# A change to a kernel

A Trainium2 kernel in raw Bass. Each change is traced through the code before it is run; then its result is given, and at the end why.

## The inputs

From the reference program:

~~~python
D_MODEL = 1024
BATCH = 1
SEQ = 512
DEPTH = 1
DEC_BATCH = 8
DEC_SEQ = 1
PAST_LEN = 2048
PAGE_SIZE = 128
DA_HEADS = D_MODEL // 256
DA_QK = 64
DA_V = 2 * DA_QK
DA_QCOLS = DA_HEADS * 2 * DA_QK
DA_COLS = 2 * DA_QCOLS + DA_HEADS * DA_V
DA_SCALE = DA_QK ** -0.5
RW_DIM = D_MODEL // 2
RW_HEAD = 64
RW_HEADS = RW_DIM // RW_HEAD
RW_W_LORA = 64
RW_A_LORA = 64
RW_G_LORA = 128
RW_PROJ = 3 * RW_DIM + RW_W_LORA + RW_A_LORA + RW_G_LORA
RW_GN_EPS = 64e-5
IN_COLS = DA_COLS + RW_PROJ
MIX_WIDTH = DA_HEADS * DA_V + RW_DIM
D_FF = ((8 * D_MODEL // 3 + 127) // 128) * 128
ROPE_THETA = 10000.0
QBLOCK = 128
ALPHA = (2 * DEPTH) ** 0.25
BETA = (8 * DEPTH) ** -0.25
LN_EPS = 1e-5
NEG = -1e30
kernel_name = 'hymba_diffattn_rwkv7_macaron_deepnorm_step'
~~~

The reference program's inputs, by name, type and shape:

~~~text
x_prompt: float32 [1, 512, 1024]
x_sample: float32 [8, 1, 1024]
cache_k: float32 [1, 160, 128, 4, 128]
cache_v: float32 [1, 160, 128, 4, 128]
state_wkv: float32 [1, 8, 8, 64, 64]
state_shift: float32 [1, 8, 1, 1792]
page_table: int32 [8, 16]
ffa_w_gu: float32 [1, 1024, 5632]
ffa_w_down: float32 [1, 2816, 1024]
ffb_w_gu: float32 [1, 1024, 5632]
ffb_w_down: float32 [1, 2816, 1024]
ln1_g: float32 [1, 1024]
ln1_b: float32 [1, 1024]
ln2_g: float32 [1, 1024]
ln2_b: float32 [1, 1024]
ln3_g: float32 [1, 1024]
ln3_b: float32 [1, 1024]
w_in: float32 [1, 1024, 3328]
w_out: float32 [1, 1024, 1024]
da_lq1: float32 [1, 64]
da_lk1: float32 [1, 64]
da_lq2: float32 [1, 64]
da_lk2: float32 [1, 64]
da_subln_g: float32 [1, 128]
rw_mu: float32 [1, 1792]
rw_w0: float32 [1, 512]
rw_w2: float32 [1, 64, 512]
rw_a0: float32 [1, 512]
rw_a2: float32 [1, 64, 512]
rw_g2: float32 [1, 128, 512]
rw_k_k: float32 [1, 512]
rw_k_a: float32 [1, 512]
rw_r_k: float32 [1, 8, 64]
rw_lnx_g: float32 [1, 512]
rw_lnx_b: float32 [1, 512]
~~~

## The kernel

This version passes the check below. Parts that the changes do not touch are left out, as marked.

~~~python
import math
import numpy as np
import concourse.bass as bass
from concourse import mybir
from contextlib import ExitStack
P = 128
D_MODEL, SEQ, DEC = 1024, 512, 8
TOK = SEQ + DEC
HALF = TOK // 2
DC = D_MODEL // P
D_FF = 2816
FC = D_FF // P
# ... lines 13 to 44 left out
class Product:
    def __init__(self, body, times, before=None):
        self.body, self.times = body, times
# ... lines 48 to 54 left out
        self.slabs = 2 * len(body)
# ... lines 56 to 61 left out
    def slab(self, i, k):
        return i * self.slabs + (2 * self.block0 + k)
    def slot(self, k):
        return (2 * self.block0 + k) % 4
    def set_uses(self, i, k):
        s = self.body[k // 2][2][k % 2]
        begun = sum(blk[3] for blk in self.body[:k // 2 + 1] if s in blk[2])
        return i * self.used[s] + (self.used0[s] + begun - 1)
PAIR_BODY = [(0, DC, (0, 1), True, True), (0, DC, (2, 3), True, True)]
IN_BODY = [(0, DC, (0, 1), True, True), (0, DC, (0, 1), True, True)]
DOWN_BODY = [(sum(DOWN_K[:r]), DOWN_K[r], sets, r == 0, r == 3) for sets in ((0, 1), (2, 3)) for r in range(4)]
def wait_from_one(eng, sem, value):
    if not isinstance(value, int) or value > 0:
        eng.wait_ge(sem, value)
def layer(nc, x_in, gu_a, down_a, w_in, w_out, gu_b, down_b, consts, vecs, lams, lora, g2,
# ... lines 77 to 85 left out
    outp = Product(PAIR_BODY[::-1], 2, inp_tail)
# ... lines 87 to 91 left out
    with ctx:
        def sb(name, shape, dt=f32, to=ctx):
            return to.enter_context(nc.sbuf_tensor(name, shape, dt))
        def sem(name):
            return ctx.enter_context(nc.semaphore(name))
        acc = [ctx.enter_context(nc.psum_tensor(f"acc{n}", [P, 2, 512], f32)) for n in range(4)]
        trunk = ExitStack()
        XH = sb("x_hi", [P, DC, TOK], f32r, trunk)
        XL = sb("x_lo", [P, DC, TOK], f32r, trunk)
        RAW = [sb(f"weights_raw{n}", [P, DC, 2 * P], f32, trunk) for n in range(2)]
        WH = [sb(f"weights_hi{n}", [P, DC, P], f32r, trunk) for n in range(4)]
        WL = [sb(f"weights_lo{n}", [P, DC, P], f32r, trunk) for n in range(4)]
# ... lines 104 to 122 left out
        Y = sb("y_sum", [P, DC, TOK])
        SCR = sb("scratch", [P, 6, TOK])
        VEC = sb("feature_vectors", [P, NVEC])
        MEAN = sb("mean_weights", [P, P])
# ... lines 127 to 129 left out
        HH = sb("hidden_hi", [P, FC, TOK], f32r, ffn)
        HL = sb("hidden_lo", [P, FC, TOK], f32r, ffn)
# ... lines 132 to 164 left out
        GS = (SCR[:, 2, :], SCR[:, 3, :])
        GROUP_STAT = SCR[:, 5, 0:HALF]
        ZERO = SCR[:, 4, 0:P]
        sems = {}
        def g(name):
            if name not in sems:
                sems[name] = sem(name)
            return sems[name]
        raw_ready = [sem(f"raw_ready{n}") for n in range(2)]
        split_hi, split_lo, slab_used = sem("split_hi"), sem("split_lo"), sem("slab_used")
        acc_free = [sem(f"acc_free{n}") for n in range(4)]
# ... lines 176 to 178 left out
        x_hi, x_ready = sem("x_hi_done"), sem("x_ready")
        gated, hidden, h_hi, h_ready = sem("gated"), sem("hidden"), sem("h_hi"), sem("h_ready")
        y_ready = sem("y_ready")
        squared, var_done, std_done, rstd_done, scaled = (
            sem(n) for n in ("squared", "var_done", "std_done", "rstd_done", "scaled"))
        stored = sem("stored")
        proj_ready = sem("proj_ready")
        def halves(t):
            return t.rearrange("p (a n) -> p a n", a=2)
        def accv(s):
            return acc[s][:, :, 0:HALF]
        def load_weights(sp, pr, i, src):
            for b, (k0, nk, _, _, _) in enumerate(pr.body):
                wait_from_one(sp, split_lo, 2 * (pr.block(i, b) - 1))
                slot = pr.raw_slot(b)
                sp.dma_start(RAW[slot][:, 0:nk, :], src(i, b)).then_inc(raw_ready[slot], 16)
        HALVES = [RAW[0][:, 4 * n:4 * n + 4, :].rearrange("p k (a n) -> p (k a) n", n=P) for n in range(2)]
        def first_low(dve, k):
            dve.wait_ge(split_hi, k + 1)
            nc.vector.tensor_tensor(WL[k][:, :, :], HALVES[k], WH[k][:, :, :].bitcast(f32), ALU.subtract).then_inc(split_lo, 1)
        def split_high(act, pr, i, k):
            b = k // 2
            nk, slot = pr.body[b][1], pr.raw_slot(b)
            act.wait_ge(raw_ready[slot], pr.raw_count(i, b))
            wait_from_one(act, slab_used, pr.slab(i, k) - 3)
            nc.scalar.activation(WH[pr.slot(k)][:, 0:nk, :], RAW[slot][:, 0:nk, P * (k % 2):P * (k % 2) + P],
                                 ACT.Copy).then_inc(split_hi, 1)
        def split_low(dve, pr, i, k):
            b = k // 2
            nk, slot = pr.body[b][1], pr.raw_slot(b)
# ... lines 209 to 215 stand in the diff
            if begins:
# ... lines 217 to 222 stand in the diff
                    for a in range(2):
                        mm = nc.tensor.matmul(acc[s][:, a, 0:HALF], w[slot][:, t, :],
                                              x[:, k0 + t, HALF * a:HALF * a + HALF],
# ... lines 226 to 233 stand in the diff
                s, slot = sets[b % 2], pr.slot(b)
                if k not in seen:
                    seen[k] = 0
                    pe.wait_ge(split_lo, pr.slab(i, b) + 1)
                    wait_from_one(pe, acc_free[s], pr.set_uses(i, b))
                if t not in order:
                    order.append(t)
                    pe.wait_ge(ready[0], ready[1] + len(order))
                seen[k] += 1
                for m, (w, x) in enumerate(((WH, hi), (WH, lo), (WL, hi))):
                    for a in range(2):
                        mm = nc.tensor.matmul(acc[s][:, a, 0:HALF], w[slot][:, t, :], x[:, t, HALF * a:HALF * a + HALF],
                                              start=seen[k] == 1 and m == 0, stop=seen[k] == nk and m == 2)
                if seen[k] == nk:
                    mm.then_inc(slab_used, 1)
        def woven(count, order, alone):
            shared = [(k, t) for t in order[:-alone] for k in range(count)]
            return shared + [(k, t) for k in range(count) for t in order[-alone:]]
        def multiply(pe, pr, i, hi, lo, ready=None, order=None):
            for k in range(pr.slabs):
                multiply_slab(pe, pr, i, k, hi, lo, ready, order)
        def gate_up_scalar(act, pr, u, i, ahead, ahead_i):
            for k in range(4):
                split_high(act, ahead, ahead_i, k)
                if k < 2:
                    act.wait_ge(slab_used, pr.slab(i - 1, k) + 1)
                    wait_from_one(act, hidden, 2 * (i - 2) + k + 1 + u * FC)
                    nc.scalar.activation(halves(SCR[:, k, :]), accv(k), ACT.Silu).then_inc(acc_free[k], 1)
                if k >= 2:
                    act.wait_ge(hidden, 2 * (i - 1) + k - 1 + u * FC)
                    nc.scalar.activation(HH[:, bass.ds(2 * (i - 1) + k - 2, 1), :], SCR[:, k:k + 1, :],
                                         ACT.Copy).then_inc(h_hi, 1)
        def gate_up_vector(dve, pr, u, i, ahead, ahead_i):
            for k in range(4):
                split_low(dve, ahead, ahead_i, k)
                if k >= 2:
                    c = 2 * (i - 1) + k - 2
                    dve.wait_ge(acc_free[k - 2], pr.set_uses(i - 1, k - 2) + 1)
                    dve.wait_ge(slab_used, pr.slab(i - 1, k) + 1)
                    dve.tensor_tensor(halves(SCR[:, k, :]), halves(SCR[:, k - 2, :]), accv(k),
                                      ALU.mult).then_inc(hidden, 1)
                    dve.wait_ge(h_hi, c + 1 + u * FC)
                    dve.tensor_tensor(HL[:, bass.ds(c, 1), :], SCR[:, k:k + 1, :],
                                      HH[:, bass.ds(c, 1), :].bitcast(f32), ALU.subtract).then_inc(acc_free[k], 1)
        def residual(dve, pr, i, k, c, coef):
            s = pr.body[k // 2][2][k % 2]
            dve.wait_ge(slab_used, pr.slab(i, k) + 1)
            chunk = halves(Y[:, bass.ds(c, 1), :].rearrange("p a n -> p (a n)"))
            xh = halves(XH[:, bass.ds(c, 1), :].rearrange("p a n -> p (a n)").bitcast(f32))
            xl = halves(XL[:, bass.ds(c, 1), :].rearrange("p a n -> p (a n)").bitcast(f32))
            nc.vector.scalar_tensor_tensor(out=chunk, in0=xh, scalar=coef, in1=accv(s), op0=ALU.mult,
                                           op1=ALU.add).then_inc(acc_free[s], 1)
            dve.wait_ge(acc_free[s], pr.set_uses(i, k) + 1)
            nc.vector.scalar_tensor_tensor(out=chunk, in0=xl, scalar=coef, in1=chunk, op0=ALU.mult,
                                           op1=ALU.add).then_inc(y_ready, 1)
        NORMED = (dn_a, outp, dn_b)
        def set_of(n, s):
            return (s + 2) % 4 if n == 1 else s
        QUART = TOK // 4
        def last_slab(n, c):
            return c - 4 if n == 1 else (6, 7, 14, 15)[c - 4]
# ... lines 295 to 300 stand in the diff
            else:
                eng.wait_ge(acc_free[last_set(n, c)], NORMED[n].set_uses(1, last_slab(n, c)) + 1)
        def folded(m):
            return SCR[:, 1, QUART * m:QUART * m + QUART]
        def folded_mean_tensor(out, x, start, stop):
            for q in range(4):
                mm = nc.tensor.matmul(out[32 * q:32 * q + 32, 0:QUART], MEAN[:, 0:32], x[:, QUART * q:QUART * q + QUART],
# ... lines 308 to 316 stand in the diff
            act.wait_ge(g("first_mean"), n + 1)
# ... lines 318 to 324 stand in the diff
            dve_then(dve, nc.vector.scalar_tensor_tensor(out=Y[:, c, :], in0=XH[:, c, :].bitcast(f32), scalar=coef, in1=SCR[:, 0, :],
                                                         op0=ALU.mult, op1=ALU.subtract))
            nc.vector.scalar_tensor_tensor(out=Y[:, c, :], in0=XL[:, c, :].bitcast(f32), scalar=coef, in1=Y[:, c, :],
                                           op0=ALU.mult, op1=ALU.add).then_inc(g("late_based"), 1)
        def late_centre_vector(dve, n, c):
            dve.wait_ge(slab_used, NORMED[n].slab(1, last_slab(n, c)) + 1)
            dve.wait_ge(g("late_based"), 4 * n + c - 3)
            s = last_set(n, c)
            nc.vector.tensor_tensor(halves(Y[:, c, :]), accv(s), halves(Y[:, c, :]), ALU.add).then_inc(acc_free[s], 1)
        def square_scalar(act, n, c):
            centred(act, n, c)
            if c >= 4:
                act.wait_ge(var_done, DC * n + c - 3)
            nc.scalar.activation(SCR[:, 1 + c % 4, :], Y[:, c, :], ACT.Square).then_inc(squared, 1)
        def variance_tensor(pe, n, c):
            if c == 0:
                centred(pe, n, 4)
            pe.wait_ge(squared, DC * n + c + 1)
            folded_mean_tensor(acc[set_of(n, 0)][:, 0, :], SCR[:, 1 + c % 4, :], c == 0, c == DC - 1).then_inc(var_done, 1)
        def down_tensor(pe, pr, n):
            for k in range(pr.slabs):
                if k == 6:
                    for s in (2, 3):
                        pe.wait_ge(acc_free[s], pr.used0[s])
                multiply_slab(pe, pr, 0, k, HH, HL)
# ... lines 350 to 356 stand in the diff
                    for c in range(2 * k - 20, 2 * k - 18):
# ... lines 358 to 364 stand in the diff
            for k in range(pr.slabs):
                split_high(act, pr, 1, k)
                if k == 6:
                    first_mean_scalar(act, n)
                if k in (9, 10, 11, 12):
                    square_scalar(act, n, k - 9)
                if k in (14, 15):
                    square_scalar(act, n, k - 10)
            if following:
                for k in range(3):
                    split_high(act, following, 0, k)
            square_scalar(act, n, 6)
        def down_vector(dve, pr, n, following=None):
            for k in range(4, pr.slabs):
                split_low(dve, pr, 0, k)
                if k in (10, 11):
                    residual(dve, pr, 0, k - 4, k - 10, 2 * ALPHA)
            for k in range(pr.slabs):
                split_low(dve, pr, 1, k)
                if k in (2, 3):
                    residual(dve, pr, 0, k + 12, k, 2 * ALPHA)
# ... lines 386 to 396 left out
            if following:
                for k in range(2):
                    split_low(dve, following, 0, k)
            late_centre_vector(dve, n, 6)
            if following:
                split_low(dve, following, 0, 2)
        def out_tensor(pe, pr, n, hi, lo):
# ... lines 404 to 417 stand in the diff
            first_mean_scalar(act, n)
            split_high(act, following, 0, 0)
            for c in range(4):
                square_scalar(act, n, c)
            for k in range(1, 3):
                split_high(act, following, 0, k)
            for c in range(4, 7):
# ... lines 425 to 436 stand in the diff
            for m in (2, 3):
                dve.wait_ge(g(f"lo_restored{m}"), 16)
            base_vector(dve, n, 4, coef)
            late_centre_vector(dve, n, 4)
            split_low(dve, following, 0, 1)
            base_vector(dve, n, 5, coef)
            late_centre_vector(dve, n, 5)
            base_vector(dve, n, 6, coef)
# ... lines 445 to 458 stand in the diff
                    pick = VEC[:, V_PICK + q:V_PICK + q + 1].broadcast_to([P, P])
# ... lines 460 to 482 stand in the diff
                pool.wait_ge(g("shift_out"), n + 1)
                for c in POOL_SHIFTS:
                    pool.tensor_tensor(Y[:, c, :], Y[:, c, :], SCR[:, 0, :], ALU.subtract).then_inc(g("shifted_pool"), 1)
        POOL_SHIFTS = (2, 4, 6)
# ... lines 487 to 492 stand in the diff
            act.wait_ge(g("shift_spread"), n + 1)
            nc.scalar.activation(halves(SCR[:, 0, :]), accv(set_of(n, 1)), ACT.Copy).then_inc(g("shift_out"), 1)
            for c in range(DC):
                act.wait_ge(scaled, DC * n + c + 1)
                bias = VEC[:, V_LN + (2 * n + 1) * DC + c:V_LN + (2 * n + 1) * DC + c + 1]
                nc.scalar.activation(XH[:, c, :] if following else Y[:, c, :], Y[:, c, :], ACT.Identity, bias=bias).then_inc(x_hi, 1)
# ... lines 499 to 505 stand in the diff
            nc.vector.tensor_tensor(Y[:, c, :], Y[:, c, :], SCR[:, 0, :], ALU.subtract).then_inc(g("shift_taken"), 1)
        def last_norm_vector(dve, n):
            late_centre_vector(dve, n, DC - 1)
            dve.wait_ge(g("shift_squared"), n + 1)
            dve.wait_ge(var_done, DC * n + DC)
            nc.vector.tensor_tensor(folded(1), acc[0][:, 0, 0:QUART], folded(0), ALU.subtract).then_inc(g("variance"), 1)
# ... lines 512 to 517 left out
            for c in range(DC):
# ... lines 519 to 525 left out
                nc.vector.scalar_tensor_tensor(out=halves(Y[:, c, :]), in0=halves(Y[:, c, :]), scalar=VEC[:, gain:gain + 1],
                                               in1=accv(2), op0=ALU.mult, op1=ALU.mult).then_inc(scaled, 1)
                if c in mine and mine.index(c) + 2 < len(mine):
                    shift_sub_last(dve, mine[mine.index(c) + 2])
        def shift_sub_last(dve, c):
            nc.vector.tensor_tensor(halves(Y[:, c, :]), halves(Y[:, c, :]), accv(1), ALU.subtract).then_inc(g("shift_taken"), 1)
        def norm_vector(dve, n, following=None):
            late_centre_vector(dve, n, DC - 1)
            dve.wait_ge(g("shift_squared"), n + 1)
            dve.wait_ge(var_done, DC * n + DC)
            nc.vector.tensor_tensor(folded(1), acc[set_of(n, 0)][:, 0, 0:QUART], folded(0), ALU.subtract).then_inc(g("variance"), 1)
            dve.wait_ge(std_done, n + 1)
            nc.vector.reciprocal(folded(3), folded(2)).then_inc(rstd_done, 1)
            shift_sub_vector(dve, n, 0)
            for c in range(DC):
                dve.wait_ge(g("inverse_spread") if c == 0 else g("inverse_out"), 2 * n + 1 if c == 0 else n + 1)
                dve.wait_ge(g("shift_taken"), DC * n + c + 1)
                gain = V_LN + 2 * n * DC + c
                nc.vector.scalar_tensor_tensor(out=halves(Y[:, c, :]), in0=halves(Y[:, c, :]), scalar=VEC[:, gain:gain + 1],
                                               in1=halves(SCR[:, 5, :]) if c else accv(set_of(n, 2)), op0=ALU.mult,
# ... lines 546 to 557 stand in the diff
            nc.vector.scalar_tensor_tensor(out=XL[:, c, :], in0=Y[:, c, :], scalar=VEC[:, b:b + 1],
                                           in1=XH[:, c, :].bitcast(f32), op0=ALU.add,
                                           op1=ALU.subtract).then_inc(x_ready, 1)
        def gate_up(step, eng, pr, u, following):
            step(eng, pr, u, 1, pr, 1)
            with eng.Fori(2, pr.times) as i:
                step(eng, pr, u, i, pr, i)
            step(eng, pr, u, pr.times, following, 0)
# ... lines 566 to 572 stand in the diff
                multiply(pe, pr, i, XH, XL)
        class Chain:
            def __init__(self, eng, sem):
                self.eng, self.sem, self.n = eng, sem, 0
            def __call__(self, ins):
                self.n += 1
                ins.then_inc(self.sem, 1)
                self.eng.wait_ge(self.sem, self.n)
        links = {}
        def chain(eng, name, ins):
            if name not in links:
                links[name] = Chain(eng, g(name))
            links[name](ins)
        def dve_then(dve, ins):
            chain(dve, "dve_links", ins)
# ... lines 588 to 597 left out
        def bank(n):
            return acc[n // 2][:, n % 2, :]
# ... lines 600 to 602 left out
        def projected(eng):
            for s in range(2):
                eng.wait_ge(acc_free[s], outp.used0[s])
# ... lines 606 to 610 left out
        def slab_of(j):
            if j < 4:
                return inp_head, 0, j
            return (inp, j // 4 - 1, j % 4) if j < 4 * inp.times + 4 else (inp_tail, 0, j % 4)
        def slab_set(j):
            pr, i, k = slab_of(j)
            return pr.body[k // 2][2][k % 2]
        def slab_drains(j):
            pr, i, k = slab_of(j)
            return pr.set_uses(i, k) + 1
        def projected_chunk(eng, c):
            j = CHUNK.index(c)
            eng.wait_ge(acc_free[slab_set(j)], slab_drains(j))
        def was_shifted(eng, c):
            eng.wait_ge(g("shifted"), SHIFTED.index(c) + 1)
# ... lines 626 to 629 left out
        def ring_order():
            jobs = []
            def add(name, reader, banks=1):
                jobs.append((name, reader, banks))
# ... lines 634 to 732 left out
        begun = {"pe": 0, "v": 0, "s": 0}
        def was_taken(eng, name):
            eng.wait_ge(g("bank_read_" + READER[name]), READS[name])
        def full(eng, name):
            eng.wait_ge(g("bank_full"), JOB_AT[name] + 1)
# ... lines 738 to 798 left out
        def decay_gate_scalar(act, i):
# ... lines 800 to 802 left out
            nc.scalar.activation(halves(LW), accv(2), ACT.Sigmoid, bias=pv(i, 0)).then_inc(g("decay_read"), 1)
        def rate_gate_scalar(act, i):
            act.wait_ge(g("lora_done"), 2 * i + 2)
            nc.scalar.activation(halves(AG), accv(2), ACT.Sigmoid, bias=pv(i, 1)).then_inc(g("rate_read"), 1)
        def gates_scalar(act, i, w, a):
            act.wait_ge(g("step_columns"), i)
            nc.scalar.activation(halves(LW), w, ACT.Sigmoid, bias=pv(i, 0)).then_inc(g("bank_read_s"), 1)
            nc.scalar.activation(halves(AG), a, ACT.Sigmoid, bias=pv(i, 1)).then_inc(g("bank_read_s"), 1)
# ... lines 811 to 857 left out
        def keys_inverse_vector(dve, i):
            was_taken(dve, ("keys", i))
            dve_then(dve, nc.vector.tensor_scalar(KN[:, 0:HALF], KN[:, 0:HALF], 1e-12, None, ALU.max))
            nc.vector.reciprocal(KN[:, 0:HALF], KN[:, 0:HALF]).then_inc(g("keys_inverse"), 1)
        def keys_taken_vector(dve, i):
            name = ("inv_keys", i)
            take(dve, name)
            was_read(nc.vector.scalar_tensor_tensor(out=halves(KN), in0=halves(pj(16 + i)), scalar=pv(i, 2), in1=wide(name),
# ... lines 866 to 876 left out
        def keys_vector(dve, i):
            dve.wait_ge(g("keys_normed"), i + 1)
            then = lambda ins: dve_then(dve, ins)
# ... lines 880 to 897 left out
        def swap_pair(n):
            return acc[3] if n in (0, 2, 4) else acc[2]
# ... lines 900 to 910 left out
        def rope_vector(dve, n):
# ... lines 912 to 915 left out
            nc.vector.tensor_tensor(halves(Y[:, 4, :]), swap_pair(n)[:, :, 0:HALF], halves(SIN), ALU.mult).then_inc(g("rope_sin"), 1)
# ... lines 917 to 919 left out
        def drain_scalar(act, j):
            pr, i, k = slab_of(j)
            s, c = slab_set(j), CHUNK[j]
            act.wait_ge(slab_used, pr.slab(i, k) + 1)
            if c < 12:
                nc.scalar.activation(halves(pj(c)), accv(s), ACT.Copy, scale=SCALE if c < DA_HEADS else 1.0)\
                    .then_inc(acc_free[s], 1)
            else:
                act.wait_ge(g("vectors_set"), 1)
                nc.scalar.activation(halves(pj(c)), accv(s), ACT.Copy, scale=KEPT[:, c - 12:c - 11])
                nc.scalar.activation(SHROWS[:, c - 12, :], acc[s][:, 1, HALF - DEC - 1:HALF], ACT.Copy).then_inc(g("dblock"), 1)
        def shift_vector(dve, j):
            s, c = slab_set(j), CHUNK[j]
            mu, out, raw = VEC[:, V_MU + c - 12:V_MU + c - 11], pj(c), acc[s]
            dve.wait_ge(g("dblock"), SHIFTED.index(c) + 1)
            for o, b, w in ((1, 0, HALF - 1), (HALF + 1, 1, SEQ - HALF - 1)):
                nc.vector.scalar_tensor_tensor(out=out[:, o:o + w], in0=raw[:, b, 0:w], scalar=mu, in1=out[:, o:o + w],
                                               op0=ALU.mult, op1=ALU.add)
            nc.vector.scalar_tensor_tensor(out=out[:, HALF:HALF + 1], in0=raw[:, 0, HALF - 1:HALF], scalar=mu,
                                           in1=out[:, HALF:HALF + 1], op0=ALU.mult, op1=ALU.add).then_inc(acc_free[s], 1)
            nc.vector.tensor_tensor(out[:, SEQ:TOK], out[:, SEQ:TOK], SHIFT[:, c - 12, :], ALU.add).then_inc(g("shifted"), 1)
        def vectors_vector(dve):
            then = lambda ins: dve_then(dve, ins)
# ... lines 943 to 953 left out
            dve.wait_ge(g("lam_exps"), 1)
            then(nc.vector.tensor_tensor(LAM[:, 0:1], LAM[:, 3:4], LAM[:, 2:3], ALU.subtract))
            then(nc.vector.tensor_scalar(LAM[:, 4:5], LAM[:, 0:1], -LAM_INIT, None, ALU.add))
        def input_tensor(pe):
            pe_groups = 0
            for j in range(N_IN):
# ... lines 960 to 966 stand in the diff
                    pe.wait_ge(acc_free[2], inp.used0[2])
                    pe.wait_ge(acc_free[3], inp.used0[3])
                    pe.wait_ge(g("consts_in"), 16)
                if 4 <= j < 12:
                    swap_tensor(pe, j - 4)
                if j in (12, 18):
# ... lines 973 to 982 left out
                if j in (15, 21):
                    pe.wait_ge(g("keys_squared"), j // 21 + 1)
                    pe.wait_ge(g("rate_read"), j // 21 + 1)
                    summed_tensor(acc[2], const(C_HEAD), KN).then_inc(g("keys_summed"), 1)
# ... lines 987 to 993 left out
        def input_scalar(act):
            for j in range(N_IN):
                if j + 4 < N_IN:
                    split_high(act, *slab_of(j + 4))
# ... lines 998 to 1012 left out
                if j in (15, 21):
                    act.wait_ge(g("keys_summed"), j // 21 + 1)
                    nc.scalar.activation(halves(KN), accv(2), ACT.Sqrt).then_inc(g("keys_normed"), 1)
# ... lines 1016 to 1021 left out
        def input_vector(dve):
            for j in range(N_IN):
                if j + 4 < N_IN:
                    split_low(dve, *slab_of(j + 4))
# ... lines 1026 to 1056 left out
        def page(k, n):
            slot = page_slot(k)
            if slot < RING_GROUPS:
                return PG[slot][:, n, :]
            return (PROJ[:, (0, 1, 4, 5)[n], 0:SEQ] if slot == RING_GROUPS else
# ... lines 1062 to 1118 left out
        def decode_sums_vector(dve):
            then = lambda ins: dve_then(dve, ins)
            dve.wait_ge(g("d_exp"), 2)
            dve.wait_ge(g("late_in"), 16)
            then(nc.vector.tensor_tensor(SM[:, 2:3], SM[:, 2:3], SM[:, 7:8], ALU.add))
            then(nc.vector.tensor_tensor(SM[:, 2:3], SM[:, 2:3], SM[:, 13:14], ALU.add))
            then(nc.vector.reciprocal(SM[:, 3:4], SM[:, 2:3]))
            then(nc.vector.tensor_scalar(SM[:, 4:5], late(L_SIGN + 1, 1), LAM[:, 4:5], late(L_SIGN, 1), ALU.mult, ALU.add))
            then(nc.vector.tensor_tensor(SM[:, 5:6], SM[:, 3:4], SM[:, 4:5], ALU.mult))
            then(nc.vector.tensor_scalar(CW[:, :], late(L_ROWS, 64), SM[:, 5:6], None, ALU.mult))
            nc.vector.tensor_scalar(WO[:, :], CW[:, :], SM[:, 7:8], None, ALU.mult).then_inc(g("d_columns"), 1)
# ... lines 1130 to 1135 left out
        def decode_weights_tensor(pe, r):
# ... lines 1137 to 1147 left out
            nc.tensor.matmul(bank(DECODE_BANK)[:, 0:64], MEAN[:, :], WO[:, :], start=True, stop=True).then_inc(g("own_spread"), 1)
# ... lines 1149 to 1177 left out
        def decode_own_vector(dve):
# ... lines 1179 to 1182 left out
            for s in range(2):
                ins = nc.vector.tensor_tensor(out[:, :, :, s], new[:, :, :, s], own[:, :, :, s, s], ALU.mult)
# ... lines 1185 to 1274 left out
        def attention_max_vector(dve, t, a, b):
            if logits_at(t, a, b):
                i, qt = logits_at(t, a, b)
                dve.wait_ge(g("logits"), 4 * i + qt + 1)
                nc.vector.reduce_max(small(qt, 0, 2), acc[2][:, :, 0:P * (qt + 1)], AX.X, negate=True).then_inc(g("max_neg"), 1)
# ... lines 1280 to 1563 left out
        def last_tensor(pe):
            begun = ([], {})
# ... lines 1566 to 1667 left out
        def states_out(eng, two):
            for i in two:
                eng.wait_ge(g("step_state"), i + 1)
                eng.dma_start(wkv_s_out[i, :, :], ST[i % 2][:, :]).then_inc(g("states_out"), 16)
                was_taken(eng, ("S", NCH - 1, i))
                eng.dma_start(wkv_out[i, :, :], state(i, NCH)).then_inc(g("states_out"), 16)
# ... lines 1674 to 1769 left out
        def step_out_vector(dve, i):
            name = ("step2", i)
            take(dve, name)
            ins = nc.vector.tensor_tensor(by_request(VB), by_request(one(name)), UNIT, ALU.mult)
# ... lines 1774 to 1778 left out
        def bonus_terms_vector(dve, i):
            dve.wait_ge(g("r_weighted"), i + 1)
            dve.wait_ge(g("step_read"), i + 1)
            nc.vector.scalar_tensor_tensor(out=pj(12 + i), in0=pj(12 + i), scalar=pv(i, 4), in1=pj(16 + i), op0=ALU.mult,
                                           op1=ALU.mult).then_inc(g("bonus_terms"), 1)
# ... lines 1784 to 1786 left out
        def bonus_vector(dve, i):
            name = ("bonus", i)
            take(dve, name)
            was_read(nc.vector.tensor_tensor(halves(pj(20 + i)), wide(name), halves(pj(20 + i)), ALU.mult), name)
# ... lines 1791 to 1793 left out
        def finish_vector(dve, i):
            u = i % 2
            take(dve, ("inv", i))
            was_read(nc.vector.scalar_tensor_tensor(out=halves(OT[u][:, :]), in0=halves(OT[u][:, :]), scalar=pv(i, 5),
# ... lines 1798 to 1802 left out
        def gate_vector(dve, i):
            u, name = i % 2, ("gate", i)
            dve.wait_ge(g("group_scaled"), i + 1)
            if i >= 2:
                was_taken(dve, name)
                nc.vector.tensor_tensor(Y[:, 4 + i, :], OT[u][:, :], SCR[:, i - 2, :], ALU.mult).then_inc(g("late_gated"), 1)
                return
            take(dve, name)
            was_read(nc.vector.tensor_tensor(halves(Y[:, 4 + i, :]), halves(OT[u][:, :]), wide(name), ALU.mult), name)
# ... lines 1812 to 1830 left out
        def levels_vector(dve, two, before, nxt):
            a, b = two
            for l in range(N_LEVELS):
# ... lines 1834 to 1841 left out
                for n, i in enumerate(two):
# ... lines 1843 to 1857 left out
                if l == 3:
                    step_out_vector(dve, a)
                    bonus_terms_vector(dve, a)
# ... lines 1861 to 1885 left out
        def chain_vector(dve, two, nxt):
            a, b = two
            for n in range(1, NCH):
# ... lines 1889 to 1892 left out
                        was_taken(dve, ("D", i))
                    if n == NCH - 1 and i >= 2:
                        dve.wait_ge(g("states_out"), 2 * 32)
                    was_read(nc.vector.scalar_tensor_tensor(out=state(i, n + 1), in0=one(name)[:, 0:CH], scalar=GAIN[:, i, n:n + 1],
                                                            in1=DG[i % 2][:, CH * n:CH * n + CH], op0=ALU.mult, op1=ALU.add), name)
                if nxt and n == 1:
# ... lines 1899 to 1910 stand in the diff
                            mixed_low(dve, i + 1, ML.chunks[4 + i], Y[:, 4 + i, :], MH.chunks[4 + i])
                    if n in (5, 6):
                        bonus_vector(dve, n - 3)
                    if n in (2, 3, 5, 6):
                        rms_inverse_vector(dve, (2, 3, 5, 6).index(n))
            if nxt:
# ... lines 1917 to 1937 left out
        def last_vector(dve):
            for c in range(1, DA_HEADS):
                rms_scale_vector(dve, c)
            for k in range(2):
                split_low(dve, outp, 0, k)
# ... lines 1943 to 1947 left out
            split_low(dve, outp, 0, 2)
            finish_vector(dve, 2)
            finish_vector(dve, 3)
            split_low(dve, outp, 0, 3)
# ... lines 1952 to 1955 left out
        RMS = SCR[:, 4, 0:SEQ]
        RMS_SQUARES = [SCR[:, n, 0:SEQ] for n in (2, 3, 4, 5)]
# ... lines 1958 to 1965 left out
        def rms_tensor(pe):
            for i in range(DA_HEADS):
                pe.wait_ge(g("m_squared"), i + 1)
                for q in range(4):
                    mm = nc.tensor.matmul(bank(RMS_BANK)[32 * q:32 * q + 32, P * i:P * i + P], MEAN[:, 0:32],
# ... lines 1971 to 1998 left out
        def request_squares_tensor(pe):
# ... lines 2000 to 2002 left out
            ring_full(nc.tensor.matmul(one(name)[:, 0:32], MEAN[:, :], SM8[:, :], start=True, stop=True))
        def request_scale_vector(dve):
            was_taken(dve, ("request_squares", 0))
            dve_then(dve, nc.vector.reciprocal(SM8[:, :], SM8[:, :]))
# ... lines 2007 to 2019 left out
        def mixed_low(dve, n, out, src, high, done=1):
            dve.wait_ge(g("mix_hi"), n)
            ins = nc.vector.tensor_tensor(out, src, high.bitcast(f32), ALU.subtract)
# ... lines 2023 to 2026 left out
        def _(sp):
# ... lines 2028 to 2055 left out
            def input_block(n):
                pr, i, k = slab_of(2 * n)
                wait_from_one(sp, split_lo, 2 * (pr.block(i, k // 2) - 1))
                slot = pr.raw_slot(k // 2)
                sp.dma_start(RAW[slot][:, :, :], w_in[ORDER[n][0] // 2, :, :].rearrange("p (k n) -> p k n", n=2 * P))\
                    .then_inc(raw_ready[slot], 16)
            first = gu_a[0, :, :].rearrange("p (s k n) -> p s k n", s=2, k=DC)
            sp.dma_start(HALVES[0], first[:, 0, :, :]).then_inc(g("first_raw"), 16)
            sp.wait_ge(x_loaded[2], 16)
            sp.dma_start(HALVES[1], first[:, 1, :, :]).then_inc(raw_ready[0], 16)
# ... lines 2066 to 2073 left out
            sp.wait_ge(slab_used, 2 * inp_head.block0)
# ... lines 2075 to 2081 left out
            sp.wait_ge(x_ready, 2 * DC)
# ... lines 2083 to 2085 left out
            sp.dma_start(hi_dram, XH[:, :, :].bitcast(f32)).then_inc(g("spilled"), 16)
            input_block(5)
            sp.dma_start(lo_dram, XL[:, :, :].bitcast(f32)).then_inc(g("spilled"), 16)
# ... lines 2089 to 2118 left out
            sp.dma_start(XH[:, :, :].bitcast(f32), hi_dram).then_inc(g("hi_restored"), 16)
            for b in range(2):
                wait_from_one(sp, split_lo, 2 * (outp.block(1, b) - 1))
                slot = outp.raw_slot(b)
                sp.dma_start(RAW[slot][:, :, :], by_pair(w_out)(1, b)).then_inc(raw_ready[slot], 16)
# ... lines 2124 to 2126 left out
                for m in (0, 1) if b == 0 else (2, 3):
                    sp.dma_start(XL[:, 2 * m:2 * m + 2, :].bitcast(f32), lo_dram[:, 2 * m:2 * m + 2, :]).then_inc(g(f"lo_restored{m}"), 16)
# ... lines 2129 to 2131 left out
            for c in range(DC):
                sp.wait_ge(x_hi, 3 * DC + c + 1)
# ... lines 2134 to 2136 left out
        def _(pool):
            pool.memset(MEAN[:, :], 1.0 / D_MODEL).then_inc(consts_set, 1)
# ... lines 2139 to 2147 left out
        def _(act):
            for n, (c0, c1) in enumerate(X_PARTS):
                act.dma_start(Y[:, c0:c1, :], x_in[:, c0:c1, :]).then_inc(x_loaded[n], 16)
            act.wait_ge(consts_set, 6)
            nc.scalar.activation(EPS[:, 5:6], EPS[:, 0:1], ACT.Copy)
            for c in range(DC):
# ... lines 2154 to 2156 left out
                nc.scalar.activation(XH[:, c, :], Y[:, c, :], ACT.Copy).then_inc(x_hi, 1)
                if c == 0:
                    act.wait_ge(g("first_raw"), 16)
                    nc.scalar.activation(WH[0][:, :, :], HALVES[0], ACT.Copy).then_inc(split_hi, 1)
            act.wait_ge(raw_ready[0], 16)
            nc.scalar.activation(WH[1][:, :, :], HALVES[1], ACT.Copy).then_inc(split_hi, 1)
# ... lines 2163 to 2178 left out
        def _(dve):
            for c in range(DC):
                dve.wait_ge(x_hi, c + 1)
                nc.vector.tensor_tensor(XL[:, c, :], Y[:, c, :], XH[:, c, :].bitcast(f32),
                                        ALU.subtract).then_inc(x_ready, 1)
# ... lines 2184 to 2294 left out
~~~

## The check

Each version is built for the chip and then run in the instruction-level simulator with its race detector on. The run must end, and the outputs must be finite and agree with the reference within bounds. A version can fail by a data race, a semaphore race, a deadlock, NaN or inf, wrong values, a read of memory that it has not written, or a refusal by the build. The simulator fills memory that was never written with NaN and refuses most reads of bytes that still belong to an earlier tile.

## Change 1, to the kernel above

~~~diff
--- before.py
+++ after.py
@@ -209,7 +209,7 @@
             dve.wait_ge(split_hi, pr.slab(i, k) + 1)
             nc.vector.tensor_tensor(WL[pr.slot(k)][:, 0:nk, :], RAW[slot][:, 0:nk, P * (k % 2):P * (k % 2) + P],
                                     WH[pr.slot(k)][:, 0:nk, :].bitcast(f32), ALU.subtract).then_inc(split_lo, 1)
-        def multiply_slab(pe, pr, i, k, hi, lo, ready=None, order=None):
+        def multiply_slab(pe, pr, i, k, hi, lo, ready=None, order=None, inside=None):
             k0, nk, sets, begins, ends = pr.body[k // 2]
             s, slot = sets[k % 2], pr.slot(k)
             pe.wait_ge(split_lo, pr.slab(i, k) + 1)
@@ -217,6 +217,8 @@
                 wait_from_one(pe, acc_free[s], pr.set_uses(i, k))
             tiles = order if order and k == 0 else list(range(nk))
             for t in tiles:
+                if inside and t == tiles[-1]:
+                    inside()
                 if ready and k == 0:
                     pe.wait_ge(ready[0], ready[1] + tiles.index(t) + 1)
                 for n, (w, x) in enumerate(((WH, hi), (WH, lo), (WL, hi))):
@@ -226,8 +228,27 @@
                                               start=begins and t == tiles[0] and n == 0,
                                               stop=ends and t == tiles[-1] and n == 2)
             mm.then_inc(slab_used, 1)
-        def multiply_woven(pe, slabs, seq, hi, lo, ready, begun=None):
+        def multiply_woven(pe, slabs, seq, hi, lo, ready, begun=None, hi_ready=None):
             order, seen = begun or ([], {})
+            if hi_ready:
+                t = seq[0][1]
+                first = [k for k, u in seq[:3]]
+                seq = seq[3:]
+                order.append(t)
+                pe.wait_ge(hi_ready[0], hi_ready[1] + 1)
+                for m, (w, x) in enumerate(((WH, hi), (WL, hi), (WH, lo))):
+                    if m == 2:
+                        pe.wait_ge(ready[0], ready[1] + 1)
+                    for k in first:
+                        pr, i, b = slabs[k]
+                        s, slot = pr.body[b // 2][2][b % 2], pr.slot(b)
+                        if m == 0:
+                            seen[k] = 1
+                            pe.wait_ge(split_lo, pr.slab(i, b) + 1)
+                            wait_from_one(pe, acc_free[s], pr.set_uses(i, b))
+                        for a in range(2):
+                            nc.tensor.matmul(acc[s][:, a, 0:HALF], w[slot][:, t, :], x[:, t, HALF * a:HALF * a + HALF],
+                                             start=m == 0, stop=False)
             for n, (k, t) in enumerate(seq):
                 pr, i, b = slabs[k]
                 _, nk, sets, _, _ = pr.body[b // 2]
@@ -295,6 +316,11 @@
         def last_set(n, c):
             k = last_slab(n, c)
             return NORMED[n].body[k // 2][2][k % 2]
+        def was_summed(eng, n, c):
+            if n == 1:
+                eng.wait_ge(acc_free[outp.body[c // 2][2][c % 2]], outp.set_uses(0, c) + 1)
+            else:
+                eng.wait_ge(y_ready, 2 * n + c + 1)
         def centred(eng, n, c):
             if c < 4:
                 eng.wait_ge(g("early_centred"), 4 * n + c + 1)
@@ -308,9 +334,11 @@
                                       start=start, stop=stop)
             return mm
         def first_mean_tensor(pe, n):
-            pe.wait_ge(g("first_summed"), 2 * (n + 1))
-            for a in range(2):
-                mm = nc.tensor.matmul(acc[set_of(n, 2)][:, a, 0:HALF], MEAN[:, :], SCR[:, 5, HALF * a:HALF * a + HALF], start=True, stop=True)
+            for c in range(3):
+                was_summed(pe, n, c)
+                for a in range(2):
+                    mm = nc.tensor.matmul(acc[set_of(n, 2)][:, a, 0:HALF], MEAN[:, :], Y[:, c, HALF * a:HALF * a + HALF],
+                                          start=c == 0, stop=c == 2)
             mm.then_inc(g("first_mean"), 1)
         def first_mean_scalar(act, n):
             nc.scalar.activation(EPS[:, 5:6], EPS[:, n:n + 1], ACT.Sqrt)
@@ -318,7 +346,7 @@
             nc.scalar.activation(halves(SCR[:, 0, :]), accv(set_of(n, 2)), ACT.Copy, scale=DC / 3.0).then_inc(g("first_mean_out"), 1)
         def early_centre_vector(dve, n, c):
             dve.wait_ge(g("first_mean_out"), n + 1)
-            dve.wait_ge(y_ready, 4 * n + c + 1)
+            was_summed(dve, n, c)
             nc.vector.tensor_tensor(Y[:, c, :], Y[:, c, :], SCR[:, 0, :], ALU.subtract).then_inc(g("early_centred"), 1)
         def base_vector(dve, n, c, coef):
             dve.wait_ge(g("first_mean_out"), n + 1)
@@ -350,7 +378,7 @@
             for k in range(pr.slabs):
                 if k == 8:
                     pe.wait_ge(g("first_mean_out"), n + 1)
-                multiply_slab(pe, pr, 1, k, HH, HL)
+                multiply_slab(pe, pr, 1, k, HH, HL, inside=(lambda: norm_ahead_tensor(pe, n, 6)) if k == 15 else None)
                 if k == 2:
                     first_mean_tensor(pe, n)
                 if k in (10, 11):
@@ -358,7 +386,6 @@
                         variance_tensor(pe, n, c)
                 if k in (12, 13):
                     variance_tensor(pe, n, k - 8)
-            variance_tensor(pe, n, 6)
         def down_scalar(act, pr, n, following=None):
             for k in range(4, pr.slabs):
                 split_high(act, pr, 0, k)
@@ -404,14 +431,12 @@
             for k in range(pr.slabs):
                 if k == 2:
                     pe.wait_ge(g("first_mean_out"), n + 1)
-                multiply_slab(pe, pr, 1, k, hi, lo)
+                multiply_slab(pe, pr, 1, k, hi, lo, inside=(lambda: norm_ahead_tensor(pe, n, 4)) if k == 3 else None)
                 if k == 0:
                     first_mean_tensor(pe, n)
                 if k == 2:
                     for c in range(4):
                         variance_tensor(pe, n, c)
-            for c in range(4, 7):
-                variance_tensor(pe, n, c)
         def out_scalar(act, pr, n, following):
             for k in range(pr.slabs):
                 split_high(act, pr, 1, k)
@@ -425,12 +450,19 @@
                 square_scalar(act, n, c)
         def out_vector(dve, pr, n, coef, following):
             for k in range(pr.slabs):
-                split_low(dve, pr, 1, k)
                 if k == 0:
                     dve.wait_ge(g("hi_restored"), 16)
                 if k % 2 == 0:
                     dve.wait_ge(g(f"lo_restored{k // 2}"), 16)
-                residual(dve, pr, 0, k, k, coef)
+                dve_then(dve, nc.vector.tensor_scalar(Y[:, k, :], XH[:, k, :].bitcast(f32), coef, None, ALU.mult))
+                nc.vector.scalar_tensor_tensor(out=Y[:, k, :], in0=XL[:, k, :].bitcast(f32), scalar=coef, in1=Y[:, k, :],
+                                               op0=ALU.mult, op1=ALU.add).then_inc(g("restored"), 1)
+            for k in range(pr.slabs):
+                s = pr.body[k // 2][2][k % 2]
+                split_low(dve, pr, 1, k)
+                dve.wait_ge(slab_used, pr.slab(0, k) + 1)
+                dve.wait_ge(g("restored"), k + 1)
+                nc.vector.tensor_tensor(halves(Y[:, k, :]), accv(s), halves(Y[:, k, :]), ALU.add).then_inc(acc_free[s], 1)
             for c in range(4):
                 early_centre_vector(dve, n, c)
             split_low(dve, following, 0, 0)
@@ -445,14 +477,18 @@
             base_vector(dve, n, 7, coef)
             late_centre_vector(dve, n, 6)
             split_low(dve, following, 0, 2)
+        def norm_ahead_tensor(pe, n, c0):
+            pe.wait_ge(g("all_summed"), 5 * (n + 1))
+            for c in range(c0, DC - 1):
+                variance_tensor(pe, n, c)
+            for m, x in enumerate((SCR[:, 5, :], Y[:, DC - 2, :])):
+                folded_mean_tensor(acc[set_of(n, 0)][:, 1, :], x, m == 0, False)
+                shift_spread_tensor(n, x, m == 0, False)
         def norm_tensor(pe, n):
-            pe.wait_ge(g("all_summed"), 6 * (n + 1))
-            folded_mean_tensor(acc[set_of(n, 0)][:, 1, :], SCR[:, 5, :], True, False)
-            shift_spread_tensor(n, SCR[:, 5, :], True)
             centred(pe, n, DC - 1)
             folded_mean_tensor(acc[set_of(n, 0)][:, 1, :], Y[:, DC - 1, :], False, True).then_inc(g("shift_folded"), 1)
             variance_tensor(pe, n, DC - 1)
-            shift_spread_tensor(n, Y[:, DC - 1, :], False).then_inc(g("shift_spread"), 1)
+            shift_spread_tensor(n, Y[:, DC - 1, :], False, True).then_inc(g("shift_spread"), 1)
             pe.wait_ge(rstd_done, n + 1)
             for s in (set_of(n, 2), set_of(n, 0)):
                 for q in range(4):
@@ -460,23 +496,17 @@
                     mm = nc.tensor.matmul(acc[s][:, q // 2, QUART * (q % 2):QUART * (q % 2) + QUART], pick, folded(3),
                                           start=True, stop=True)
                 mm.then_inc(g("inverse_spread"), 1)
-        def shift_spread_tensor(n, x, first):
+        def shift_spread_tensor(n, x, start, stop):
             for a in range(2):
-                mm = nc.tensor.matmul(acc[set_of(n, 1)][:, a, 0:HALF], MEAN[:, :], x[:, HALF * a:HALF * a + HALF], start=first, stop=not first)
+                mm = nc.tensor.matmul(acc[set_of(n, 1)][:, a, 0:HALF], MEAN[:, :], x[:, HALF * a:HALF * a + HALF], start=start, stop=stop)
             return mm
         def norm_pool(pool, n):
-            for c in range(1, 3):
-                pool.wait_ge(y_ready, 4 * n + c + 1)
+            for c in range(1, DC - 2):
+                centred(pool, n, c)
                 if c > 1:
-                    pool.wait_ge(g("first_summed"), 2 * n + c - 1)
+                    pool.wait_ge(g("all_summed"), 5 * n + c - 1)
                 elif n:
                     pool.wait_ge(g("shift_spread"), n)
-                pool.tensor_tensor(SCR[:, 5, :], Y[:, 0, :] if c == 1 else SCR[:, 5, :], Y[:, c, :], ALU.add)\
-                    .then_inc(g("first_summed"), 1)
-            for c in range(1, DC - 1):
-                centred(pool, n, c)
-                if c > 1:
-                    pool.wait_ge(g("all_summed"), 6 * n + c - 1)
                 pool.tensor_tensor(SCR[:, 5, :], Y[:, 0, :] if c == 1 else SCR[:, 5, :], Y[:, c, :], ALU.add)\
                     .then_inc(g("all_summed"), 1)
             if n == 2:
@@ -487,6 +517,7 @@
         def norm_scalar(act, n, following=None):
             square_scalar(act, n, DC - 1)
             act.wait_ge(g("shift_folded"), n + 1)
+            act.wait_ge(var_done, DC * n + DC)
             nc.scalar.activation(folded(0), acc[set_of(n, 0)][:, 1, 0:QUART], ACT.Square).then_inc(g("shift_squared"), 1)
             act.wait_ge(g("variance"), n + 1)
             nc.scalar.activation(folded(2), folded(1), ACT.Sqrt, bias=EPS[:, n:n + 1]).then_inc(std_done, 1)
@@ -499,7 +530,7 @@
                 if following and c == 0:
                     act.wait_ge(g("inverse_spread"), 2 * (n + 1))
                     nc.scalar.activation(halves(SCR[:, 5, :]), accv(set_of(n, 0)), ACT.Copy).then_inc(g("inverse_out"), 1)
-                if following and c == 2:
+                if following and c == 1:
                     split_high(act, following, 0, 3)
         def shift_sub_vector(dve, n, c):
             dve.wait_ge(g("shift_out"), n + 1)
@@ -546,12 +577,9 @@
                                                op1=ALU.mult).then_inc(scaled, 1)
                 if c + 1 < DC:
                     shift_sub_vector(dve, n, c + 1)
-                if following and c >= 1:
-                    low_part(dve, n, c - 1)
-                if following and c == 2:
+                low_part(dve, n, c)
+                if c == 1:
                     split_low(dve, following, 0, 3)
-            if following:
-                low_part(dve, n, DC - 1)
         def low_part(dve, n, c):
             b = V_LN + (2 * n + 1) * DC + c
             dve.wait_ge(x_hi, DC * (n + 1) + c + 1)
@@ -566,7 +594,8 @@
         def gate_up_tensor(pe, pr, n):
             if n:
                 seq = [(k, t) for t in (0, 1) for k in range(3)] + [(3, 0), (3, 1)] + woven(4, list(range(2, DC)), 2)
-                multiply_woven(pe, [(pr, 0, k) for k in range(4)], seq, XH, XL, (x_ready, DC * n))
+                pe.wait_ge(g("inverse_out"), 2)
+                multiply_woven(pe, [(pr, 0, k) for k in range(4)], seq, XH, XL, (x_ready, DC * n), hi_ready=(x_hi, DC * n))
             else:
                 multiply(pe, pr, 0, XH, XL, (x_ready, DC * n))
             with pe.Fori(1, pr.times) as i:
@@ -960,7 +989,8 @@
                 pr, i, k = slab_of(j)
                 if j == 0:
                     seq = [(n, t) for t in (0, 1) for n in range(3)] + [(3, 0), (3, 1)] + woven(4, list(range(2, DC)), 2)
-                    multiply_woven(pe, [slab_of(n) for n in range(4)], seq, XH, XL, (x_ready, DC))
+                    pe.wait_ge(g("inverse_out"), 1)
+                    multiply_woven(pe, [slab_of(n) for n in range(4)], seq, XH, XL, (x_ready, DC), hi_ready=(x_hi, DC))
                 if j > 3:
                     multiply_slab(pe, pr, i, k, XH, XL)
                 if j == 4:
@@ -1899,12 +1929,13 @@
                     decode_max_vector(dve, 3)
                 if n == 4:
                     step_out_vector(dve, b)
-                    if nxt:
-                        decode_sums_vector(dve)
-                    bonus_terms_vector(dve, b)
+                if nxt and n == 5:
+                    decode_sums_vector(dve)
                 if nxt and n >= 5:
                     for name in OPENED_AT[n]:
                         opened_vector(dve, name)
+                if n == 5:
+                    bonus_terms_vector(dve, b)
                 if not nxt:
                     if n == 1:
                         for i in range(2):
~~~

### Trace

1. Hunks, in order.
 - `multiply_slab` gains `inside`, called before the last tile.
 - `multiply_woven` gains `hi_ready`: a first pass over three slabs on chunk `t`, touching `acc`, `WH`, `WL`, XH and XL.
 - `was_summed` is new: it waits on `acc_free` for n = 1 and on `y_ready` otherwise.
 - `first_mean_tensor` drops the wait on `first_summed` and accumulates Y chunks 0..2 into `acc[set_of(n, 2)]`.
 - `early_centre_vector` uses `was_summed`.
 - `down_tensor` and `out_tensor` pass `norm_ahead_tensor` as `inside` and lose their trailing variances.
 - `out_vector` pre-computes Y (`restored`), then adds the bank.
 - `norm_ahead_tensor`, `norm_tensor`, `shift_spread_tensor` and `norm_pool` move to a count of 5 `all_summed` per norm.
 - `norm_scalar` gains a `var_done` wait, and `split_high` 3 moves to c == 1.
 - `norm_vector` runs `low_part` in step with c.
 - `gate_up_tensor` and `input_tensor` gain an `inverse_out` wait and `hi_ready`.
 - `decode_sums_vector` and `bonus_terms_vector` move to n == 5.

2. `multiply_woven`. `seq[:3]` is (0,0), (1,0), (2,0). The first pass sets `seen[k] = 1` and uses `start=m == 0`. The loop then sees (0,1): `seen` becomes 2, `t` = 1 is new, and the wait is `ready[1] + 2`. (3,0) starts its own bank with `seen` = 1. Each slab still reaches `seen[k] == nk` at 8, so `slab_used` is incremented once per slab. The count is right.

3. Are the norm's banks free when this early pass starts? The pass needs `x_hi` at DC*(n + 1) + 1 after norm n, which follows `scaled` for c = 0, and that is the read of `accv(set_of(n, 2))`. `shift_out`, the read of set 1, precedes it on the scalar queue, and the subtraction for c = 0 waited on it. Set 0 is read for `inverse_out`, and the added waits of 1 (input, after norm 0) and 2 (second gate-up, after norm 1) cover that. Those banks are covered.

4. Does `norm_vector` hang? For c = 0 the vector engine raises `scaled`, then waits for `x_hi`. The scalar engine raises it on `scaled` alone, then waits for `inverse_spread` and raises `inverse_out`, which c = 1 needs. At c = 1 the scalar engine raises `x_hi`, then runs `split_high` 3, and `split_low` 3 follows `low_part` 1. Slab 3 is first needed at (3,0), after `x_ready` reaches chunk 1. There is no cycle. The Y read in `low_part` is ordered by `scaled` and then `x_hi`.

5. `y_ready` counts. `residual` now runs only in `down_vector`: c = 0, 1 at k = 10, 11 of pass 0 and c = 2, 3 at k = 2, 3 of pass 1, so four per down product. `2 * n + c + 1` gives 1..4 for n = 0 and 5..8 for n = 2. This agrees.

6. `norm_pool`. c = 1..5 gives 5 increments per norm, and `5 * n + c - 1` chains them. Chunk 6 and chunk 7 enter on the tensor engine separately. `norm_ahead_tensor` reads Y chunk 6 after `variance_tensor` for c = 6, whose `squared` wait follows `centred` for 6. The sum covers eight chunks.

7. `first_mean_tensor`, n = 0. The new lines are `for c in range(3): was_summed(pe, n, c)` followed at once by a matmul into `acc[set_of(n, 2)]` with `start=c == 0`. For n = 0 that bank pair is `acc[2]`. Who else holds `acc[2]` then? DOWN_BODY uses sets (0, 1) in blocks 0..3 and (2, 3) in blocks 4..7. So slab 14 of pass 0 (block 7, `sets[0]`) leaves its finished sum in `acc[2]`. It is drained by `residual(dve, pr, 0, k + 12, k, 2 * ALPHA)` at k = 2 of pass 1, which reads `in1=accv(s)` with s = 2 and yields chunk c = 2.

8. What does the tensor engine wait for before its c = 0 matmul? `y_ready >= 1`, met by chunk 0, which was drained from set 0 during pass 0. The c = 1 wait is for chunk 1, from set 1. Only the c = 2 wait, `y_ready >= 3`, implies that `acc[2]` was read, and it comes after four matmuls into `acc[2]`, the first two with `start=True`.

9. Does an earlier wait on the tensor queue cover it? Pass 1 slabs 0, 1, 2 use sets 0, 1, 0. Slabs 0 and 1 wait on `acc_free[0]` and `acc_free[1]`. Slab 2 waits on `split_lo` for slab (1, 2), but the vector queue issues `split_low(dve, pr, 1, k)` before that k = 2 `residual`, so this wait stops short of the drain. The wait `if k == 8` on `first_mean_out` comes later. In the old code `first_summed >= 2` came from the pool after `y_ready` for chunk 2, so the removed wait carried the drain of `acc[2]`.

10. In the other direction, the drain waits only for `slab_used` of slab (0, 14), long past. Nothing orders the vector read of `acc[2]` with the tensor write of `acc[2]`. The PSUM page of the Trainium skill says that a TensorE write and a VectorE read on one bank and quadrant at once are a collision, which the hardware neither arbitrates nor stalls.

11. n = 1 shows the same shape. `set_of(1, 2)` is 0, and `outp.body` is PAIR_BODY reversed, so c = 0 waits on `acc_free[2]`, c = 1 on `acc_free[3]` and c = 2 on `acc_free[0]`. `acc[0]` still holds slab (0, 2). `out_tensor` calls this after slab (1, 0), which waited only on `acc_free[2]` and `split_lo`. The c = 0 matmul may therefore overwrite `acc[0]` before the vector engine's k = 2 drain.

12. `out_vector`. Could the early Y writes disturb the mixed operands? The old code already wrote Y chunks 0..3 with no wait for pass 1's reads of `hi` and `lo`, so those do not lie in Y 0..3. The last readers of Y 0..3 before this point stand in left-out lines. `lo_restored0` and `lo_restored1` are issued after a wait on pass 0's `split_lo` alone, as far as printed, so no cycle shows. `restored` orders each add.

13. Weighing. The counts, the weaving and the norm ordering hold. The fault is the first matmul of the new mean, which writes `acc[2]` (norms 0 and 2) or `acc[0]` (norm 1) two waits too early, against an undrained sum. On likely timing the drain finishes during the preceding slab, so values may well survive. The missing order itself is present on every schedule, and the race detector should report it in norm 0, before any wrong value. The forecast is a data race on PSUM.

Verdict before the run: it fails with a data race (chance of passing: 7 in 100).

### Result

The version failed with a data race.

~~~text
PsumBankConflict: PSUM bank conflict (core 0): PE WRITE(acc2) and the earlier DVE READ(acc2) both use PSUM bank 4, partitions 0-31, and nothing orders them: the earlier instruction is DVE instruction #120 and engine PE is only synchronized with DVE instructions through #119.
Prior Instruction I-3744 : DVE TensorScalarPtr wait:S[slab_used]>=59 out=[dt.float32@y_sum_set+1040:[[4160, 128], [1, 520]]] in=[dt.float32@x_hi_set+1040:[[4160, 128], [1, 520]], 2.378414230005442, dt.float32@acc2_set:[[1024, 128], [512, 2], [1, 260]]] op0=AluOpType.mult reverse0=False op1=AluOpType.add reverse1=False apply_transpose=False is_tensor_scalar_addr=False is_scalar_tensor_tensor=True is_tensor_tensor_scan=False negate_second_output=False  update:S[acc_free2]++1
Current Instruction I-6205 :  PE Matmult wait:S[y_ready]>=1 out=[dt.float32@acc2_set:[[1024, 128], [1, 260]]] in=[dt.float32@y_sum_set:[[4160, 128], [1, 260]], dt.float32@mean_weights_set:[[128, 128], [1, 128]]] start_tensor_calc=True stop_tensor_calc=False tile_size=(128, 128) tile_position=(0, 0) 
~~~

## Trying a fix

Steps 7 to 10 found this. The current matmul waits `y_ready` >= 1 and writes acc2; DVE #120, writing `y_sum` from 1040 (chunk 2), is the drain, and PE knows only #119. Step 11's norm 1 needs the same: chunk 2's wait before the first matmul.

~~~diff
--- before.py
+++ after.py
@@ -335,4 +335,5 @@
             return mm
         def first_mean_tensor(pe, n):
+            was_summed(pe, n, 2)
             for c in range(3):
                 was_summed(pe, n, c)
~~~

Chunk 2's drain reads `acc[set_of(n, 2)]` in all three norms, so waiting for it first orders the read before every mean matmul. The same wait already stood before the c = 2 matmuls, with no increment between, so moving it forward adds no cycle. The remaining risk is a second fault hidden by this one, likeliest in the early `Y` writes of `out_vector` or the moved decode steps, whose partners are left out. Chance of passing: 80 in 100.

The patched version passed the check.

The run confirms that chunk 2's wait, placed before the first matmul, removes the reported conflict; the version was not run on a chip. The patch cures the fault, in norm 1 as well as norms 0 and 2. It gives up the start of the mean on chunks 0 and 1 before chunk 2 is drained, which is the overlap that the bank forbids. The later c = 2 wait is now redundant. The early `Y` writes and the moved decode steps passed together with it, and neither was tested alone.

## Why change 1 failed

The deciding rule, from the PSUM page of the Trainium skill, is that a TensorE write and a VectorE read of one bank and quadrant must be ordered. Before the change the wait on `first_summed` stood first, and the pool raised it to the count that each norm waits for only after chunk 2 was summed. By that page, on a chip the overlap raises a collision with wrong reads, and an early `start=True` could overwrite the undrained sum.

The trace in hindsight. Steps 7 to 10 decided it, and they hold. Step 11's second case, `acc[0]` in norm 1, has the same shape. No run of the failing version reached it, and the patched version orders it by the same added wait, there on `acc_free[0]`. Step 12 rested partly on left-out lines; the patched version keeps the early `Y` writes and passes in the simulator.

To carry over. When one wait ahead of an accumulation group is split into a wait per operand, check which of them also guarded the destination bank: the first matmul into that bank, whatever its `start` flag, must be ordered after the drain that this wait covered.
